# A change to a kernel

A Trainium2 kernel in raw Bass. Each change is traced through the code before it is run; then its result is given, and at the end why.

## The inputs

From the reference program:

~~~python
D_MODEL = 1024
BATCH = 1
SEQ = 256
DEPTH = 1
D_FF = 2816
PLE_DIM = 256
HG_HEADS = 4
HG_KDIM = 128
HG_VDIM = 128
HG_FDIM = HG_HEADS * HG_KDIM
HG_WIDTH = HG_HEADS * HG_VDIM
CHUNK = 64
MLA_HEADS = 4
Q_LORA = 256
KV_LORA = 128
NOPE_DIM = 128
ROPE_DIM = 64
V_DIM = 128
QK_DIM = NOPE_DIM + ROPE_DIM
MLA_WIDTH = MLA_HEADS * V_DIM
QBLOCK = 128
ROPE_THETA = 10000.0
MIX_WIDTH = HG_WIDTH + MLA_WIDTH
IN_SIZES = (HG_FDIM, HG_FDIM, HG_WIDTH, HG_WIDTH, Q_LORA, KV_LORA, ROPE_DIM)
IN_WIDTH = sum(IN_SIZES)
EPS = 1e-6
POOL_GROUPS = 4
POOL_WINDOWS = (2, 4, 8, 16)
POOL_GROUP_W = 128
POOL_W = POOL_GROUPS * POOL_GROUP_W
POOL_OUT_GROUP_W = D_MODEL // POOL_GROUPS
ATTN_HEADS = 16
HEAD_DIM = 64
ATTN_W = ATTN_HEADS * HEAD_DIM
Q_BLOCK = 128
N_BRANCH = 2
IN_W = POOL_W + 3 * ATTN_W + ATTN_HEADS + N_BRANCH * D_MODEL
PEER_HEADS = 8
N_KEYS = 128
N_EXPERTS = N_KEYS * N_KEYS
PEER_HALF = 128
PEER_KEY_DIM = 2 * PEER_HALF
PEER_TOPK = 16
TOK_CHUNK = 128
N_MOD = 6
def setup_inputs(seed=0):
    out = dict(first_inputs(seed))
    for name, value in second_inputs(seed + 1).items():
        if name != "x":
            out[name + "_2"] = value
    return out
def setup_inputs(seed=0):
    import zlib
    import numpy as np
    out = dict(_drawn_inputs(seed))
    spreads = {}
    factors = {'ln_ffn1': 4.16,
     'ln_mix': 2.889,
     'hg_out_norm': 4.942,
     'q_a_norm': 8.0,
     'kv_a_norm': 7.815,
     'ln_ffn2': 5.098,
     'ln_ple': 64.0,
     'norm1_g_2': 4.739,
     'pool_scale_2': 6.008,
     'norm2_g_2': 31.832,
     'final_g_2': 7.905}
    for name, (base, spread) in spreads.items():
        noise = np.random.default_rng([zlib.crc32(name.encode()), seed]).standard_normal(out[name].shape)
        drawn = base * np.exp(spread * noise) if base else spread * noise
        out[name] = __import__('jax').numpy.asarray(drawn.astype(out[name].dtype))
    for name, factor in factors.items():
        out[name] = (out[name] * factor).astype(out[name].dtype)
    return out
~~~

## The kernel

This version passes the check below. Parts that the changes do not touch are left out, as marked.

~~~python
from contextlib import ExitStack
import numpy as np
import concourse.bass as bass
from concourse import mybir
P = 128
T = 256
TB = T // P
D = 1024
C = D // P
FF = 2816
FC = FF // P
FB = FF // T
HH = 4
ROPE = 64
QK = 128 + ROPE
AH = 16
AD = 64
PH = 8
NK = 128
TK = 16
EPS = 1e-6
# ... lines 22 to 26 left out
MODS = 6 * D // T
# ... lines 28 to 32 left out
GROUPS = TK // GROUP
FEW = 4
DIAGS = 8
UNITS = PH * TB
# ... lines 37 to 57 left out
S_END = S_PQ + PH
# ... lines 59 to 77 left out
def pick_groups(j):
    sizes = [GROUP] * GROUPS if j < UNITS - 1 else [GROUP, 2, 2, 2, 2, 1, 1, 1, 1]
    return [(q, sum(sizes[:q]), size) for q, size in enumerate(sizes)]
def tensor_order():
    def weighs(first, upto):
        return [("weigh", g) for g in range(first, upto)]
    def queries(first, upto):
        return [("query", hd) for hd in range(first, upto)]
    return (queries(0, 4) + weighs(0, 8) + queries(4, 5) + weighs(8, 12) + queries(5, 6) + weighs(12, 16)
            + queries(6, 7) + weighs(16, 24) + queries(7, 8) + weighs(24, UNITS * TK))
def query_home(hd):
    return 6 + hd if hd < RAW else hd - RAW
def row_homes():
    homes = [(buffer, None) for buffer in range(PH, SLOTS)]
    for step, n in tensor_order():
        homes.append((query_home(n), ("queried", n + 2)) if step == "query" else (homes[n][0], ("weighed", n + 1)))
# ... lines 94 to 99 stand in the diff
    return f"landed_rows{buffer}", 16 * sum(b == buffer for b, _ in HOMES[:g + 1])
def columns(widths):
    at, out = 0, {}
    for name, width in widths:
        out[name] = (at, at + width)
        at += width
    return out, at
VEC, N_VEC = columns([("ffn1", C), ("mix", C), ("ffn2", C), ("ple", C), ("final1", C), ("norm1", C),
                      ("norm2", C), ("pool_scale", C), ("hg_norm", HH), ("q_a", 2), ("kv_a", 1),
                      ("lb", 2 * HH), ("c", C), ("b_mod", 6 * C), ("b_f", 1)])
CON, N_CON = columns([("ident", P), ("swap", ROPE), ("causal", 2 * P), ("iota", TK), ("inv_freq", 1),
                      ("is_value", 1), ("not_value", 1), ("sel_q", AH), ("sel_k", AH)])
SMALL, N_SMALL = columns([("w_q_up", 2 * HH * QK), ("w_kv_up", HH * 2 * P), ("w_ple", 2 * D),
                          ("w_pool", 4 * T)])
class Chain:
# ... lines 115 to 122 left out
    def apart(self):
        self.eng.sem_inc(self.waited, 1)
# ... lines 125 to 129 left out
def program(nc, a, out):
    with ExitStack() as ctx:
        sems = {}
        def S(name):
            if name not in sems:
                sems[name] = ctx.enter_context(nc.semaphore(name))
            return sems[name]
        def sb(name, shape, dt=F32):
            return ctx.enter_context(nc.sbuf_tensor(name, shape, dt))
        ps = ctx.enter_context(nc.psum_tensor("ps", [P, 8, 512], F32))
# ... lines 140 to 143 left out
        keys = sb("keys", [P, 2 * PH, P])
        with nc.sbuf_tensor("rows_l", [P, 2 * D], F32) as rows_l:
# ... lines 146 to 150 left out
        ones = sb("ones", [P, P])
        zeros = sb("zeros", [P, P])
# ... lines 153 to 157 left out
        lb = sb("lb", [P, 8, HH])
        sin = sb("sin", [ROPE, T])
        with nc.sbuf_tensor("rows_s", [P, 2 * D], F32) as rows_s:
# ... lines 161 to 165 left out
        rinv = sb("rinv", [P, 2 * TB])
        with nc.sbuf_tensor("rows_w", [P, 4, 2 * D], F32) as rows_w:
# ... lines 168 to 170 left out
        with nc.sbuf_tensor("rows_x", [P, 2, 2 * D], F32) as rows_x:
# ... lines 172 to 190 left out
        def K(name, rows=P):
            lo, hi = CON[name]
            return con[0:rows, lo:hi]
        ident = K("ident")
# ... lines 195 to 225 left out
        at = 0
# ... lines 227 to 236 left out
        gtrow, fgrow = small[:, PH * 512:PH * 512 + D], e["qT"]
        gtb = inv_count[:, :, :].rearrange("p g t -> p (g t)").rearrange("p (c t) -> p c t", c=C)
        rows_a = heads(e["rows"], 6)
        out_rows = h[:, :, :].rearrange("p c t -> p (c t)").rearrange("p (b n) -> p b n", b=TB)
        scores = small[:, 0:PH * 512].rearrange("p (h b n) -> p h b n", h=PH, b=TB)
        squares = scores[:, 0:4, 0, :]
# ... lines 243 to 259 left out
        def expert_rows(g):
            return buffer(HOMES[g][0])
        def diagonal(g):
            home = (silu, pT)[g % DIAGS // 4][:, :, :].rearrange("p c t -> p (c t)")
            return home[:, g % 4 * P:(g % 4 + 1) * P]
        def unit(j):
            few = e["few"][:, j % FEW * 96:(j % FEW + 1) * 96]
            return {"expo": few[:, 0:16], "total": few[:, 16:17], "less": few[:, 17:18], "inv": few[:, 18:19],
# ... lines 268 to 276 left out
        def _(sp):
            def row(src, at):
                return src[at, :, :] if isinstance(at, int) else src[bass.ds(at, 1), :, :].rearrange("a p n -> p (a n)")
            def load(slot, turn=0):
                r, src = slot % RAW, row(a["w"], turn + slot)
                if slot >= RAW:
                    for t in range(2):
                        name, n = low_part(2 * (slot - RAW) + t)
                        sp.wait_ge(S(name), turn + n)
                        if not isinstance(turn, int):
                            sp.sem_inc(S("sp_waited"), 1)
                sp.dma_start(ring[:, r, :], src).then_inc(S(f"landed{r}"), 16)
            def load_mod(j, turn=0):
                r, src = j % MOD_RING, row(a["wmod"], turn + j)
                if j >= MOD_RING or not isinstance(turn, int):
                    sp.wait_ge(S("mod_summed"), turn + (j - MOD_RING + 1))
                sp.dma_start(wm[:, r, :, :].rearrange("p k n -> p (k n)"), src
                             ).then_inc(S(f"mod_landed{r}"), 16)
            def load_later(i):
                if i in (0, 2, 4):
                    at = slice(i * N_SMALL // 6, (i + 2) * N_SMALL // 6)
                    sp.dma_start(small[:, at], a["small"][:, at]).then_inc(S("small_landed"), 16)
                if i == 1:
                    sp.dma_start(lev_mask[:, :, :], a["lev_mask"]).then_inc(S("small_landed"), 16)
                if i == 3:
                    sp.dma_start(inv_count[:, :, :].rearrange("p g t -> p (g t)"),
                                 a["inv_count"].partition_broadcast(P).rearrange("p a t -> p (a t)")
                                 ).then_inc(S("small_landed"), 16)
                if i == 5:
                    sp.dma_start(wf[:, :, :], a["wf"]).then_inc(S("small_landed"), 16)
                    sp.dma_start(pT[:, :, :], a["p"]).then_inc(S("p_landed"), 16)
                if i == 6:
                    sp.dma_start(keys[:, :, :], a["keys"]).then_inc(S("small_landed"), 16)
            def swiglu(slot, mod):
# ... lines 311 to 318 left out
                with sp.Fori(1, turns) as i:
# ... lines 320 to 328 left out
            for half in range(2):
                at = slice(half * C // 2, (half + 1) * C // 2)
                sp.dma_start(h[:, at, :], a["x"][:, at, :]).then_inc(S(f"x_landed{half}"), 16)
# ... lines 332 to 336 left out
            sp.wait_ge(S("tiles_done"), tiles_after(S_OUT))
# ... lines 338 to 340 left out
            def load_query(hd):
                sp.dma_start(buffer(query_home(hd)), row(a["w"], weight_slot(S_PQ + hd))
                             ).then_inc(S(f"query_landed{hd}"), 16)
            sp.wait_ge(S("attended"), 5)
            sp.wait_ge(S("low_x"), 7 * C)
            for hd in range(RAW, 2 * RAW):
                load_query(hd)
            for hd in range(RAW):
                load(weight_slot(S_PQ + hd))
            for hd in range(2 * RAW, PH):
                load_query(hd)
# ... lines 352 to 358 stand in the diff
            mm = nc.tensor.matmul
            def bank(n, turn=0):
                if n >= BANKS:
                    pe.wait_ge(S("banks_freed"), turn + (n - BANKS + 1))
                return n % BANKS
            def split_tile(tile, turn=0):
                name, n = low_part(tile)
# ... lines 366 to 385 left out
            def tokens(n):
# ... lines 387 to 392 left out
                for b in range(TB):
                    for k in range(C):
                        cols = slice(b * P, (b + 1) * P)
# ... lines 396 to 400 left out
            def modulation(n, turn=0):
                pe.wait_ge(S("mod_summed"), turn + (n + MOD_RING))
                for j in range(2 * MOD_RING):
                    to = ps[:, 7, 2 * n + j:2 * n + j + 1] if isinstance(turn, int) else \
                        ps[:, 7, bass.ds(turn * 2 + (2 * n + j), 1)]
                    last = mm(to, mod_sum[:, j // 2, (j % 2) * P:(j % 2 + 1) * P], ones[:, 0:1], start=True, stop=True)
                last.then_inc(S("mod_read"), 1)
            def keep_busy(n, bank):
                for _ in range(n):
                    mm(ps[:, bank, 3 * P:4 * P], ones[:, :], ones[:, :], start=True, stop=True, skip_group_check=True)
            def sums_of_tokens(bank, x, c):
                if c == 0:
                    mm(ps[:, bank, 0:T], zeros[:, :], ones[:, :].unsqueeze(1).to_broadcast([P, TB, P]), start=True,
                       stop=False, skip_group_check=True)
                for b in range(TB):
                    last = mm(ps[:, bank, b * P:(b + 1) * P], x[:, c, b * P:(b + 1) * P], ones[:, :], start=False,
                              stop=(c == C - 1), skip_group_check=True)
# ... lines 418 to 425 left out
            def spread(m):
                pe.wait_ge(S("root_inverted"), m + 1)
                for b in range(TB):
                    last = mm(ps[:, 4, T + b * P:T + (b + 1) * P], rinv[:, b:b + 1].to_broadcast([P, P]), ident,
                              start=True, stop=True, skip_group_check=True)
                last.then_inc(S("spread"), 1)
            def swiglu(n, mod, blocks_before, m, split_at):
# ... lines 433 to 436 left out
                with pe.Fori(1, turns) as i:
# ... lines 438 to 562 left out
            def latent_sums():
# ... lines 564 to 567 left out
                mm(to[:, 1, :], ones[:, :], csq[:, 2, :], start=True, stop=True).then_inc(S("latent_ready"), 1)
# ... lines 569 to 704 left out
            def fa_value(group):
                def value(hd):
                    head = 4 * group + hd
                    rows = slice((hd % 2) * AD, (hd % 2 + 1) * AD)
# ... lines 709 to 772 left out
            def query_weights(hd):
                if hd < RAW:
                    slot = weight_slot(S_PQ + hd)
                    pe.wait_ge(S(f"landed{slot % RAW}"), 16 * (slot // RAW + 1))
# ... lines 777 to 786 left out
            def first_query():
                w = query_weights(0)
                for b in range(TB):
                    cols = slice(b * P, (b + 1) * P)
                    for k in range(C):
                        if b == 0:
                            pe.wait_ge(S("shifted"), C + k + 1)
                        for t in range(2):
                            last = mm(ps[:, first_banks[b], t * P:(t + 1) * P], w[t][:, k, :], sq[:, k, cols],
                                      start=False, stop=(k == C - 1), skip_group_check=True)
# ... lines 797 to 808 left out
            def key_scores(hd):
                r = (S_PQ + hd) % BANKS
                pe.wait_ge(S("queries_copied"), hd + 2)
                for b in range(TB):
# ... lines 813 to 817 left out
            def turn_around(src, n):
# ... lines 819 to 821 left out
                elif turned == 1:
                    pe.wait_ge(S("banks_freed"), S_PQ + 1)
                else:
                    pe.wait_ge(S("turned_copied"), turned - 1)
                b, half = n // 2, n % 2
                for c in range(4):
                    last = nc.tensor.transpose(ps[:, 6 + turned % 2, c * P:(c + 1) * P],
                                               src[:, half * 4 + c, b * P:(b + 1) * P], ident)
                last.then_inc(S("turned"), 1)
                turned += 1
            def turn_residual():
                pe.wait_ge(S("banks_freed"), S_END)
                for b in range(TB):
                    for c in range(C):
                        last = nc.tensor.transpose(ps[:, 2 * b + c // 4, (c % 4) * P:(c % 4 + 1) * P],
                                                   h[:, c, b * P:(b + 1) * P], ident)
                last.then_inc(S("residual_turned"), 1)
            def weigh(acc, j, k, rows, first=False):
# ... lines 840 to 849 stand in the diff
            assert TK % SLOTS == 0 and TK % DIAGS == 0
            first_query()
            for step, n in tensor_order():
                if step == "weigh" and n < LOOPED * TK:
                    weigh(4, n // TK, n % TK, expert_rows(n), n == 0)
                    if n == 27:
                        key_scores(PH - 1)
# ... lines 857 to 863 left out
                if step == "query" and n >= 2:
                    query(n, lambda: key_scores(n - 1))
                    if n == 2:
                        for part in range(2, 4):
                            turn_around(sq, part)
            turn_residual()
            pe.wait_ge(S("turned_copied"), 6)
# ... lines 871 to 878 stand in the diff
            own = Chain(act, S("act_own"), S("act_waited"))
            act.dma_start(vec[:, :], a["vec"]).then_inc(S("vec_landed"), 16)
            act.dma_start(con[:, :], a["con"]).then_inc(S("con_landed"), 16)
            act.dma_start(posi[:, :], a["pos"].partition_broadcast(ROPE).rearrange("p a t -> p (a t)")
                          ).then_inc(S("pos_landed"), 16)
            def square(m, c):
                if m == 0:
# ... lines 886 to 892 left out
                scale = coef[:, 3 * C + c:3 * C + c + 1] if m == 4 else 1.0
                fn(sq[:, c, :], h[:, c, :], ACT.Square, scale=scale).then_inc(S("squared"), 1)
            def plain_square(c):
                fn(ga[:, c, :], h[:, c, :], ACT.Square).then_inc(S("plain_squared"), 1)
            def load_root():
                fn(std[:, 1, 4:5], eps[:, 0:1], ACT.Sqrt)
            def root(m):
                act.wait_ge(S("sum_ready"), m + 1)
                fn(std[:, 0, 0:TB], ps[:, 4, 0:T:P], ACT.Sqrt, bias=eps[:, 1:2] if m == 4 else eps[:, 0:1], scale=1.0 / D
# ... lines 902 to 913 left out
            def high(tile, turn=0):
                slot = tile // 2
                if tile % 2 == 0:
                    act.wait_ge(S(f"landed{slot % RAW}"), turn * (16 // RAW) + 16 * (slot // RAW + 1))
# ... lines 918 to 920 left out
                fn(whi[:, tile % TILES, :], ring[:, slot % RAW, at:at + TILE], ACT.Copy).then_inc(S("high_w"), 1)
# ... lines 922 to 930 left out
            def high_x(c, x=sq):
                fn(nh[:, c, :], x[:, c, :], ACT.Copy).then_inc(S("high_x"), 1)
# ... lines 933 to 945 left out
            def bounds_exp():
                act.wait_ge(S("lb_shifted"), 1)
                fn(lb[:, 2:4, :], lb[:, 0:2, :], ACT.Exp).then_inc(S("lb_exp"), 1)
            def sines():
                act.wait_ge(S("angle"), 1)
                own(fn(sin[:, :], ang[:, 0, :], ACT.Sin))
                fn(cos[:, :], ang[:, 0, :], ACT.Sin, scale=0.5).then_inc(S("sines"), 1)
            def gate(n, b, before, turn=0):
# ... lines 954 to 959 left out
                fn(gh[:, 2 * b:2 * b + 2, :] if isinstance(b, int) else gh[:, bass.ds(b * 2, 2), :],
                   silu[:, :, :], ACT.Copy).then_inc(S("high_gu"), 1)
# ... lines 962 to 998 left out
            fn(csq[:, 0:2, :], cq[:, 0:2, :], ACT.Square).then_inc(S("latent_squared"), 1)
# ... lines 1000 to 1002 left out
            fn(csq[:, 2, :], cq[:, 2, :], ACT.Square).then_inc(S("latent_squared"), 1)
# ... lines 1004 to 1014 left out
            fn(std[:, 1, :], ps[:, 6, T:2 * T], ACT.Sqrt, bias=eps[:, 0:1], scale=1.0 / P).then_inc(S("latent_copied"), 1)
# ... lines 1016 to 1032 left out
            fn(m["o"], ps[:, 0:2, :].rearrange("p b n -> p (b n)"), ACT.Copy).then_inc(S("hg_copied"), 1)
            act.wait_ge(S("hg_sums"), 1)
            fn(ostd[:, :, :].rearrange("p h t -> p (h t)"), ps[:, 2:4, :].rearrange("p b n -> p (b n)"), ACT.Sqrt,
               bias=eps[:, 0:1], scale=1.0 / P).then_inc(S("hg_std"), 1)
# ... lines 1037 to 1043 left out
            def turned_probs(n, prT):
# ... lines 1045 to 1047 left out
                fn(prT, ps[:, 5:8, :].rearrange("p b n -> p (b n)"), ACT.Copy).then_inc(S("probsT_copied"), 1)
# ... lines 1049 to 1085 left out
            fn(std[:, 1, 0:TB], ps[:, 7, 0:T:P], ACT.Sqrt, bias=eps[:, 0:1], scale=1.0 / D).then_inc(S("plain_std"), 1)
# ... lines 1087 to 1089 left out
            for dst, base in ((qp, S_IN2), (kp, S_IN2 + 4)):
                for j in range(4):
# ... lines 1092 to 1094 left out
                    copied(base + j, fn(dst[AD:P, 4 * j + 1:4 * j + 4:2, :], src[AD:P, :, :], ACT.Copy))
# ... lines 1096 to 1099 left out
            for j in range(4):
                product(S_IN2 + 8 + j)
                copied(S_IN2 + 8 + j, fn(v2[:, :, j * T:(j + 1) * T], pair((S_IN2 + 8 + j) % BANKS), ACT.Copy))
            def in2_out(j):
                slot = S_IN2 + 12 + j
                product(slot)
                if j < 2:
                    copied(slot, fn(up[:, 2 * j:2 * j + 2, 16:16 + T], pair(slot % BANKS), ACT.Copy))
# ... lines 1108 to 1144 left out
            def gate_exp(j):
                u = unit(j)
                act.wait_ge(S("chosen"), j + 1)
                fn(u["expo"], u["vals"][:, 32:48], ACT.Exp, bias=u["less"], accum_out=u["total"]
                   ).then_inc(S("gates_exp"), 1)
            def turned_out(to):
                nonlocal turned
                act.wait_ge(S("turned"), turned + 1)
                fn(to, ps[:, 6 + turned % 2, :], ACT.Copy).then_inc(S("turned_copied"), 1)
                turned += 1
            def first_out(b):
                act.wait_ge(S("queried"), b + 1)
                fn(qT[:, 0:2, b * P:(b + 1) * P], heads(ps[:, (S_PQ % BANKS, 5)[b], 0:T], 2), ACT.Copy
                   ).then_inc(S("queries_copied"), 1)
                act.wait_ge(S("key_scores"), b + 1)
                fn(scores[:, 0, b, :], ps[:, 6 + b, 0:T], ACT.Copy).then_inc(S(("first_copied", "banks_freed")[b]), 1)
            def query_out(hd):
# ... lines 1162 to 1164 left out
                fn(qT[:, hd % 2 * 2:hd % 2 * 2 + 2, :], pair((S_PQ + hd) % BANKS), ACT.Copy
                   ).then_inc(S("queries_copied"), 1)
            def scores_out(hd):
                act.wait_ge(S("key_scores"), hd + 2)
                fn(scores[:, hd, :, :].rearrange("p b n -> p (b n)"), ps[:, (S_PQ + hd) % BANKS, :], ACT.Copy
                   ).then_inc(S("banks_freed"), 1)
            def activate(j, q, first, size):
                u = unit(j)
                act.wait_ge(S("dotted"), j * TK + first + size)
# ... lines 1174 to 1176 left out
                for k in range(first, first + size):
                    g = j * TK + k
                    if g >= DIAGS:
                        act.wait_ge(S("weighed"), g - DIAGS + 1)
                    fn(diagonal(g), ident, ACT.Copy, scale=u["w"][:, k:k + 1]).then_inc(S("diagonals"), 1)
            def finish(b):
                if b == 1:
# ... lines 1184 to 1191 stand in the diff
                act.wait_ge(S("first_half"), b + 1)
                fn(lb[:, 6 + b, 0:1], lb[:, 4 + b, 1:2], ACT.Sqrt, bias=lb[:, 6 + b, 2:3], scale=1.0 / D
                   ).then_inc(S("last_std"), 1)
            act.wait_ge(S("banks_freed"), S_PQ)
            first_out(0)
            first_out(1)
# ... lines 1198 to 1200 left out
            for n in range(2):
                turned_out(gtrow[:, n * 512:(n + 1) * 512])
# ... lines 1203 to 1209 left out
            fn(lb[:, 7, 3:4], eps[:, 0:1], ACT.Gelu)
# ... lines 1211 to 1228 left out
            act.dma_start(fgrow, a["final_g"].partition_broadcast(P).rearrange("p a t -> p (a t)")
# ... lines 1230 to 1232 left out
            for j in range(LOOPED, UNITS):
                for q, first, size in pick_groups(j):
                    activate(j, q, first, size)
                if j + AHEAD < UNITS:
                    gate_exp(j + AHEAD)
                if j == PH + 1:
# ... lines 1239 to 1248 stand in the diff
            own = Chain(dve, S("dve_own"), S("dve_waited"))
            def cols(ap, n):
                return ap.unsqueeze(2).to_broadcast([ap.shape[0], ap.shape[1], n])
            def over(ap, n):
                return ap.unsqueeze(1).to_broadcast([ap.shape[0], n, ap.shape[1]])
            def inverse_std(m):
                dve.wait_ge(S("std_ready"), m + 1)
                v.reciprocal(rinv[:, 0:TB], std[:, 0, 0:TB]).then_inc(S("root_inverted"), 1)
# ... lines 1257 to 1279 left out
            def low_shifted(at, first):
                for c in range(C):
                    dve.wait_ge(S("high_x"), at * C + c + 1)
                    v.scalar_tensor_tensor(nl[:, c, :], sq[:, c, :], mod[:, first + c:first + c + 1],
                                           nh[:, c, :].bitcast(F32), ALU.add, ALU.subtract).then_inc(S("low_x"), 1)
# ... lines 1285 to 1290 left out
            def angles(part):
                if part == 0:
                    rows = V("lb", 0, 2 * HH).rearrange("p (r h) -> p r h", r=2)
                    own(v.tensor_tensor(lb[:, 4, :], rows[:, 0, :], rows[:, 1, :], ALU.max))
                    v.tensor_tensor(lb[:, 0:2, :], rows, over(lb[:, 4, :], 2), ALU.subtract).then_inc(S("lb_shifted"), 1)
# ... lines 1296 to 1300 left out
                    own(v.tensor_scalar(ang[:, 2, :], ang[:, 1, :], ROUND, None, ALU.add))
                else:
                    own(v.tensor_scalar(ang[:, 1, :], ang[:, 2, :], ROUND, None, ALU.subtract))
                    for part in TURN:
                        own(v.scalar_tensor_tensor(ang[:, 0, :], ang[:, 1, :], -part, ang[:, 0, :], ALU.mult, ALU.add))
                    v.tensor_scalar(ang[:, 0, :], ang[:, 0, :], HALF_TURN, -HALF_TURN, ALU.min, ALU.max
                                    ).then_inc(S("angle"), 1)
            def bounds():
                dve.wait_ge(S("sines"), 1)
                own(v.tensor_tensor(ang[:, 2, :], cos[:, :], cos[:, :], ALU.mult))
                own(v.tensor_scalar(cos[:, :], ang[:, 2, :], -2.0, 1.0, ALU.mult, ALU.add))
                dve.wait_ge(S("lb_exp"), 1)
                own(v.tensor_tensor(lb[:, 4, :], lb[:, 2, :], lb[:, 3, :], ALU.add))
                own(v.reciprocal(lb[:, 5, :], lb[:, 4, :]))
                own(v.tensor_tensor(lb[:, 0, :], lb[:, 2, :], lb[:, 5, :], ALU.mult))
                own(v.tensor_scalar(lb[:, 1, :], lb[:, 0, :], -1.0, 1.0, ALU.mult, ALU.add))
            def gated(n, b, before, turn=0):
# ... lines 1318 to 1322 left out
                at = slice(2 * b, 2 * b + 2) if isinstance(b, int) else bass.ds(b * 2, 2)
                v.tensor_tensor(gl[:, at, :], silu[:, :, :], gh[:, at, :].bitcast(F32), ALU.subtract
                                ).then_inc(S("low_gu"), 1)
            def weighted(j, pairs, turn=0, part=None):
# ... lines 1327 to 1333 left out
                for k in {None: range(1, C), 0: range(1, C // 2), 1: range(C // 2, C)}[part]:
                    own(v.scalar_tensor_tensor(to, wm[:, r, k, :], V("c", k), to, ALU.mult, ALU.add))
                if part in (None, 1):
                    dve.sem_inc(S("mod_summed"), 1)
# ... lines 1338 to 1357 left out
            def half_residual(slot, mod):
                turns = FB // 2
                for j in range(C):
                    product(slot + j)
                    v.scalar_tensor_tensor(h[:, j, :], ps[:, (slot + j) % BANKS, 0:T], 0.5, h[:, j, :], ALU.mult,
                                           ALU.add).then_inc(S("banks_freed"), 1)
# ... lines 1364 to 1371 left out
            dve.sem_inc(S("gain_squared"), 1)
# ... lines 1373 to 1393 left out
            def widen(n):
# ... lines 1395 to 1397 left out
                whole = src[:, 0:blocks].rearrange("p (n two) -> p n two", two=2)
# ... lines 1399 to 1403 left out
                dve.sem_inc(S("level_operands"), 1)
# ... lines 1405 to 1416 left out
            for n in range(2, LEVELS + 1):
# ... lines 1418 to 1422 left out
                if n >= 5:
# ... lines 1424 to 1429 left out
                    dve.sem_inc(S("rotated"), 1)
            dve.wait_ge(S("level_ready"), LEVELS + 2)
            v.tensor_copy(m["sc7"], ps[:, 4, :]).then_inc(S("scores_built"), 1)
            v.tensor_tensor(rot[0:ROPE, :, :], rot[0:ROPE, :, :], rt[0:ROPE, :, :], ALU.add).then_inc(S("rope_done"), 1)
# ... lines 1434 to 1445 left out
            def inverses(n, at):
                st = at["st"]
                for b in range(TB):
                    dve.wait_ge(S("probs_exp"), TB * n + b + 1)
# ... lines 1450 to 1478 left out
            for j in range(4):
# ... lines 1480 to 1486 left out
                dve.sem_inc(S("ple_added"), 1)
# ... lines 1488 to 1497 left out
            v.reciprocal(rinv[:, TB:2 * TB], std[:, 1, 0:TB]).then_inc(S("plain_inverted"), 1)
# ... lines 1499 to 1541 left out
            def branch(g):
# ... lines 1543 to 1545 left out
                v.tensor_tensor(gb[:, two, :], gb[:, two, :], ga[:, two, :], ALU.add).then_inc(S("branches"), 1)
            scale = float(AD) ** -0.5
# ... lines 1548 to 1561 left out
            logits(4, s, scale)
# ... lines 1563 to 1578 left out
            for j in range(4):
                product(S_OUT2 + j)
                for t in range(2):
                    c = 2 * j + t
                    ins = v.scalar_tensor_tensor(h[:, c, :], pair((S_OUT2 + j) % BANKS)[:, t, :],
                                                 mod[:, 2 * C + c:2 * C + c + 1], h[:, c, :], ALU.mult, ALU.add)
                ins.then_inc(S("banks_freed"), 1)
            modulated_norm(5, V("norm2", 0, C), 4 * C)
            v.tensor_tensor(gtb, cols(mod[:, 5 * C:6 * C], P),
                            ones[:, :].unsqueeze(1).to_broadcast([P, C, P]), ALU.mult).then_inc(S("gate_columns"), 1)
# ... lines 1589 to 1597 left out
            def choose_keys(j, p):
                head, b = j % PH, j // PH
# ... lines 1600 to 1605 left out
            def choose_pairs(j):
                u = unit(j)
                own(v.tensor_copy(work[:, 512:544], index))
                own(v.tensor_tensor(cand.rearrange("p (i j) -> p i j", i=TK), cols(u["vals"][:, 0:TK], TK),
                                    over(u["vals"][:, TK:2 * TK], TK), ALU.add))
                top16(cand, u["vals"][:, 32:48], index[:, 0:16], work[:, 256:512])
                v.tensor_scalar(u["less"], u["vals"][:, 32:33], -1.0, None, ALU.mult).then_inc(S("chosen"), 1)
            def choose_experts(j):
                own(v.tensor_scalar(index[:, 16:32], index[:, 0:16], TK - 1, None, ALU.bitwise_and))
                own(v.tensor_scalar(index[:, 0:16], index[:, 0:16], 4, None, ALU.logical_shift_right))
                own(v.tensor_copy(work[:, 544:576], index))
                hot = e["oh"].rearrange("p (k j) -> p k j", j=TK)
                own(v.tensor_tensor(hot, cols(work[:, 544:576], TK), over(iota, 2 * TK), ALU.is_equal))
                hot4 = e["oh"].rearrange("p (s k j) -> p s k j", s=2, j=TK)
                lists = work[:, 512:544].rearrange("p (s j) -> p s j", s=2).unsqueeze(2).to_broadcast([P, 2, TK, TK])
                own(v.tensor_tensor(hot4, hot4, lists, ALU.mult))
                own(v.tensor_reduce(work[:, 576:608], hot, AX, ALU.add))
                if j >= FEW:
                    dve.wait_ge(S("weighed"), (j - FEW + 1) * TK)
                v.scalar_tensor_tensor(unit(j)["index"], work[:, 576:592], float(NK), work[:, 592:608],
                                       ALU.mult, ALU.add).then_inc(S("indices"), 1)
            def choose(j, part):
                if j >= UNITS:
# ... lines 1629 to 1631 left out
                elif part == 2:
# ... lines 1633 to 1635 left out
            def dots(j, first, size):
                u = unit(j)
                for k in range(first, first + size):
                    g = j * TK + k
                    landed, n = rows_landed(g)
                    dve.wait_ge(S(landed), n)
                    own(v.tensor_tensor_reduce(out=e["junk"], in0=expert_rows(g)[:, 0:D], in1=h2[:, j // PH, :], scale=1.0,
                                               scalar=0.0, op0=ALU.mult, op1=ALU.add, accum_out=u["dots"][:, k:k + 1]))
                    dve.sem_inc(S("dotted"), 1)
            def weigh(j, q, first, size):
                u, at = unit(j), slice(first, first + size)
                if q == 0:
                    dve.wait_ge(S("gates_exp"), j + 1)
                    own(v.reciprocal(u["inv"], u["total"]))
# ... lines 1650 to 1668 stand in the diff
            def scaled_first():
                inverse(0)
# ... lines 1671 to 1684 stand in the diff
            choose(1, 1)
            choose(1, 2)
            dve.wait_ge(S("turned_copied"), 2)
            dots(0, 0, GROUP)
            weigh(0, 0, 0, GROUP)
            choose(1, 3)
            dots(0, GROUP, GROUP)
            weigh(0, 1, GROUP, GROUP)
            choose(AHEAD, 0)
            choose(AHEAD, 1)
            for j in range(UNITS):
                if j == PH:
                    dve.wait_ge(S("turned_copied"), 6)
                for q, first, size in pick_groups(j):
                    if j == 0 and q < 2:
                        continue
# ... lines 1701 to 1714 stand in the diff
            g = nc.gpsimd
            own = Chain(pool, S("pool_own"), S("pool_waited"))
            g.memset(eps[:, 0:1], EPS)
            g.memset(eps[:, 1:2], EPS * EPS)
            g.memset(zeros[:, :], 0.0)
            g.memset(ones[:, :], 1.0).then_inc(S("constants"), 2)
# ... lines 1721 to 1724 left out
            def swiglu(n):
                turns = FB // 2
                with pool.Fori(0, turns) as i:
# ... lines 1728 to 1746 left out
            pool.sem_inc(S("padded"), 1)
# ... lines 1748 to 1752 left out
            for dst, src, first, lag in ((s1, up, 0, 1), (s2, s1, 1, 2), (s4, s2, 1, 4), (s8, s4, 1, 8)):
                groups = dst.shape[1]
                own(g.tensor_tensor(dst[:, :, t0:t0 + T], src[:, first:first + groups, t0:t0 + T],
                                    src[:, first:first + groups, t0 - lag:t0 - lag + T], ALU.add))
# ... lines 1757 to 1764 left out
            def fetch(j, k):
                g = j * TK + k
# ... lines 1767 to 1770 left out
                    pool.wait_ge(S(freed[0]), freed[1])
                if home == SLOTS - 1 and not freed:
                    pool.wait_ge(S("turned"), 4)
                nc.gpsimd.indirect_dma_start(buffer(home), None, a["expert_uv"],
                                             bass.IndirectOffsetOnAxis(ap=unit(j)["index"][:, k:k + 1], axis=0)
                                             ).then_inc(S(f"landed_rows{home}"), 16)
# ... lines 1777 to 1782 stand in the diff
ROUND = float(1.5 * 2 ** 23)
def constants():
    con = np.zeros((P, N_CON), np.float32)
    def put(name, value, rows=P):
        con[:rows, CON[name][0]:CON[name][1]] = value
    put("ident", np.eye(P))
    swap = np.zeros((ROPE, ROPE))
    half = ROPE // 2
    for i in range(half):
        swap[i + half, i] = -1.0
        swap[i, i + half] = 1.0
    put("swap", swap, ROPE)
    tri = np.where(np.arange(P)[:, None] >= np.arange(P)[None, :], 0.0, NEG)
    put("causal", np.concatenate([np.zeros((P, P)), tri], 1))
    put("iota", np.arange(TK)[None, :])
    inv = (10000.0 ** (-np.arange(half, dtype=np.float64) / half)).astype(np.float32)
    put("inv_freq", np.concatenate([inv, inv])[:, None], ROPE)
    rows = np.arange(P) % 64
    put("is_value", (rows < AH)[:, None].astype(np.float32))
    put("not_value", ((rows >= AH) & (rows < 2 * AH))[:, None].astype(np.float32))
    put("sel_q", (rows[:, None] == AH + np.arange(AH)[None, :]).astype(np.float32))
    put("sel_k", (rows[:, None] == np.arange(AH)[None, :]).astype(np.float32))
    at = np.arange(P)
    masks = np.zeros((P, LEVELS + 1, P), np.int32)
# ... lines 1807 to 1812 left out
def kernel(**inputs):
# ... lines 1814 to 1826 left out
        both = [blocks(w[0]).reshape(FB, 2 * C, P, P) for w in (gate, up)]
        return np.stack(both, 1).reshape(-1, P, P)
    latent = np.concatenate([w_in[:, 2048:2496], np.zeros((D, 64), np.float32)], 1)
# ... lines 1830 to 1842 left out
    wf = np.zeros((D, 96), np.float32)
    b_f = np.zeros((P, 1), np.float32)
    for at in (0, 16, 64, 80):
        wf[:, at:at + AH] = f_cols
        b_f[at:at + AH, 0] = x["b_f_2"][0]
    table = {"ffn1": "ln_ffn1", "mix": "ln_mix", "ffn2": "ln_ffn2", "ple": "ln_ple", "final1": "ln_final",
             "norm1": "norm1_g_2", "norm2": "norm2_g_2", "pool_scale": "pool_scale_2", "hg_norm": "hg_out_norm",
             "q_a": "q_a_norm", "kv_a": "kv_a_norm", "lb": "hg_lb_logits", "c": "c_2", "b_mod": "b_mod_2"}
    vec = np.concatenate([b_f if n == "b_f" else by_feature(x[table[n]]) for n in VEC], 1)
    small = np.concatenate([slots(x["w_q_up"][0], HH * QK)[0], x["w_kv_up"][0], slots(x["w_ple_proj"][0], D)[0],
                            x["w_pool_2"][0].transpose(1, 0, 2).reshape(P, 4 * T)], 1)
    arrays = {
# ... lines 1855 to 1860 left out
        "keys": x["peer_sub_keys_2"][0].reshape(2 * PH, NK, P).transpose(2, 0, 1),
        "expert_uv": np.concatenate([x["peer_u_2"][0], x["peer_v_2"][0]], 1),
        "final_g": x["final_g_2"].reshape(1, D),
# ... lines 1864 to 1874 left out
~~~

## The check

Each version is built for the chip and then run in the instruction-level simulator with its race detector on. The run must end, and the outputs must be finite and agree with the reference within bounds. A version can fail by a data race, a semaphore race, a deadlock, NaN or inf, wrong values, a read of memory that it has not written, or a refusal by the build. The simulator fills memory that was never written with NaN and refuses most reads of bytes that still belong to an earlier tile.

## Change 1, to the kernel above

~~~diff
--- before.py
+++ after.py
@@ -94,6 +94,7 @@
     return homes[:UNITS * TK]
 HOMES = row_homes()
 LOOPED = 2
+LATE = 6
 assert all(HOMES[g][0] == HOMES[g - TK][0] for g in range((LOOPED + 1) * TK, UNITS * TK))
 def rows_landed(g):
     buffer = HOMES[g][0]
@@ -352,7 +353,7 @@
             sp.wait_ge(S("out_ready"), 1)
             sp.dma_start(out[0:P, :], out_rows[:, 0, :]).then_inc(S("stored"), 16)
             sp.wait_ge(S("out_ready"), 2)
-            sp.dma_start(out[P:T, 0:512], out_rows[:, 1, 0:512]).then_inc(S("stored"), 16)
+            sp.dma_start(out[P:T, 512:D], out_rows[:, 1, 512:D]).then_inc(S("stored"), 16)
             sp.wait_ge(S("stored"), 16 * 3)
         @block.tensor
         def _(pe):
@@ -840,10 +841,25 @@
                 pe.wait_ge(S("diagonals"), j * TK + (k + 1))
                 half = mm(ps[:, acc, :], diagonal(k), rows[:, D:D + 512], start=first, stop=False,
                           skip_group_check=True)
-                if k == TK - 1:
+                if k == (TK - 1 if acc == 4 else TK - LATE - 1):
                     half.then_inc(S("half_weighed"), 1)
                 mm(ps[:, acc + 1, :], diagonal(k), rows[:, D + 512:2 * D], start=first, stop=False,
                    skip_group_check=True).then_inc(S("weighed"), 1)
+            def weigh_late(k, rows):
+                for x in range(2):
+                    if x == 0:
+                        pe.wait_ge(S("diagonals"), (UNITS - 1) * TK + k + 1)
+                    pe.wait_ge(S("rows_scaled"), 2 * (k - TK + LATE) + x + 1)
+                    half = mm(ps[:, 2 + x, :], diagonal(k), rows[:, D + x * 512:D + (x + 1) * 512], start=False,
+                              stop=(k == TK - 1), skip_group_check=True)
+                    if x == 1:
+                        half.then_inc(S("weighed"), 1)
+                    elif k == TK - 1:
+                        half.then_inc(S("half_final"), 1)
+            def add_gated(x):
+                pe.wait_ge(S("summed"), 2 + x + 1)
+                mm(ps[:, 2 + x, :], ident, out_rows[:, 1, x * 512:(x + 1) * 512], start=False, stop=False,
+                   skip_group_check=True)
             def weigh_unit(acc, j, opens=False):
                 for k in range(TK):
                     weigh(acc, j, k, expert_rows(LOOPED * TK + k), opens and k == 0)
@@ -871,8 +887,16 @@
             with pe.Fori(LOOPED, PH) as j:
                 weigh_unit(4, j)
             weigh_unit(6, PH, opens=True)
-            with pe.Fori(PH + 1, 2 * PH) as j:
+            with pe.Fori(PH + 1, 2 * PH - 1) as j:
                 weigh_unit(6, j)
+            for k in range(TK):
+                rows = expert_rows((UNITS - 1) * TK + k)
+                if k < TK - LATE:
+                    weigh(6, UNITS - 1, k, rows)
+                else:
+                    weigh_late(k, rows)
+                if k in (TK - 4, TK - 3):
+                    add_gated(k - TK + 4)
         @block.scalar
         def _(act):
             fn = nc.scalar.activation
@@ -1184,8 +1208,14 @@
                     fn(lb[:, 7, 3:4], eps[:, 0:1], ACT.Sqrt)
                 for x in range(2):
                     at = slice(x * 512, (x + 1) * 512)
-                    act.wait_ge(S("summed"), 2 * b + x + 1)
-                    fn(squares[:, 2 * x:2 * x + 2, :], out_rows[:, b, at].rearrange("p (k n) -> p k n", k=2), ACT.Square,
+                    if b == 0:
+                        act.wait_ge(S("summed"), x + 1)
+                    elif x == 0:
+                        act.wait_ge(S("half_final"), 1)
+                    else:
+                        act.wait_ge(S("weighed"), UNITS * TK)
+                    whole = ps[:, 2 + x, :] if b else out_rows[:, 0, at]
+                    fn(squares[:, 2 * x:2 * x + 2, :], whole.rearrange("p (k n) -> p k n", k=2), ACT.Square,
                        accum_out=lb[:, 4 + b, x:x + 1]
                        ).then_inc(S("squares_summed"), 1)
                 act.wait_ge(S("squares_summed"), 2 * b + 2)
@@ -1239,10 +1269,10 @@
                     finish(0)
             finish(1)
             act.wait_ge(S("inverted"), 1)
-            act.wait_ge(S("gained"), 2)
-            fn(out_rows[:, 1, 512:D], e["junk"][:, 512:D], ACT.Copy, scale=lb[:, 7, 1:2]).then_inc(S("second_ready"), 1)
+            act.wait_ge(S("gained"), 1)
+            fn(out_rows[:, 1, 0:512], e["junk"][:, 0:512], ACT.Copy, scale=lb[:, 7, 1:2]).then_inc(S("second_ready"), 1)
             act.wait_ge(S("second_ready"), 1)
-            act.dma_start(out[P:T, 512:D], out_rows[:, 1, 512:D]).then_inc(S("stored"), 16)
+            act.dma_start(out[P:T, 0:512], out_rows[:, 1, 0:512]).then_inc(S("stored"), 16)
         @block.vector
         def _(dve):
             v = nc.vector
@@ -1650,19 +1680,28 @@
                 dve.wait_ge(S("gelu_ready"), j * GROUPS + q + 1)
                 v.scalar_tensor_tensor(u["w"][:, at], u["act"][:, at], u["inv"], u["expo"][:, at], ALU.mult, ALU.mult
                                        ).then_inc(S("weights"), 1)
-            def total(b):
+            def first_half(b):
+                dve.wait_ge(S("squares_summed"), 2 * b + 1)
+                v.tensor_scalar(lb[:, 6 + b, 2:3], lb[:, 4 + b, 0:1], 1.0 / D, EPS, ALU.mult, ALU.add
+                                ).then_inc(S("first_half"), 1)
+            def total_first():
                 for x in range(2):
                     at = slice(x * 512, (x + 1) * 512)
                     if x == 0:
-                        dve.wait_ge(S("half_weighed"), (b + 1) * PH)
+                        dve.wait_ge(S("half_weighed"), PH)
                     else:
-                        dve.wait_ge(S("weighed"), (b + 1) * PH * TK)
-                    own(v.tensor_tensor(e["junk"][:, at], ps[:, 4 + 2 * b + x, :], gtrow[:, at], ALU.mult))
-                    own(v.tensor_tensor(out_rows[:, b, at], e["junk"][:, at], ps[:, 2 * b + x, :], ALU.add))
+                        dve.wait_ge(S("weighed"), PH * TK)
+                    own(v.tensor_tensor(e["junk"][:, at], ps[:, 4 + x, :], gtrow[:, at], ALU.mult))
+                    own(v.tensor_tensor(out_rows[:, 0, at], e["junk"][:, at], ps[:, x, :], ALU.add))
                     dve.sem_inc(S("summed"), 1)
-                dve.wait_ge(S("squares_summed"), 2 * b + 1)
-                v.tensor_scalar(lb[:, 6 + b, 2:3], lb[:, 4 + b, 0:1], 1.0 / D, EPS, ALU.mult, ALU.add
-                                ).then_inc(S("first_half"), 1)
+                first_half(0)
+            def gated_last(x):
+                at = slice(x * 512, (x + 1) * 512)
+                if x == 0:
+                    dve.wait_ge(S("half_weighed"), 2 * PH)
+                else:
+                    dve.wait_ge(S("weighed"), UNITS * TK - LATE)
+                v.tensor_tensor(out_rows[:, 1, at], ps[:, 6 + x, :], gtrow[:, at], ALU.mult).then_inc(S("summed"), 1)
             def inverse(b):
                 dve.wait_ge(S("last_std"), b + 1)
                 own(v.reciprocal(lb[:, 6 + b, 1:2], lb[:, 6 + b, 0:1]))
@@ -1671,14 +1710,14 @@
                 v.scalar_tensor_tensor(out_rows[:, 0, :], out_rows[:, 0, :], lb[:, 6, 1:2], fgrow, ALU.mult, ALU.mult
                                        ).then_inc(S("out_ready"), 1)
             def scaled_last():
-                for x in range(2):
-                    at = slice(x * 512, (x + 1) * 512)
-                    own(v.tensor_tensor(e["junk"][:, at], out_rows[:, 1, at], fgrow[:, at], ALU.mult))
-                    dve.sem_inc(S("gained"), 1)
+                dve.wait_ge(S("half_final"), 1)
+                v.tensor_tensor(e["junk"][:, 0:512], ps[:, 2, :], fgrow[:, 0:512], ALU.mult).then_inc(S("gained"), 1)
+                first_half(1)
                 inverse(1)
                 dve.sem_inc(S("inverted"), 1)
-                v.tensor_scalar(out_rows[:, 1, 0:512], e["junk"][:, 0:512], lb[:, 7, 1:2], None, ALU.mult
-                                ).then_inc(S("out_ready"), 1)
+                dve.wait_ge(S("weighed"), UNITS * TK)
+                v.scalar_tensor_tensor(out_rows[:, 1, 512:D], ps[:, 3, :], lb[:, 7, 1:2], fgrow[:, 512:D], ALU.mult, ALU.mult
+                                       ).then_inc(S("out_ready"), 1)
             for part in range(GROUPS):
                 choose(0, part)
             choose(1, 0)
@@ -1701,14 +1740,15 @@
                     dots(j, first, size)
                     choose(j + AHEAD, q)
                     weigh(j, q, first, size)
+                    if j == UNITS - 1 and q in (4, 5):
+                        gated_last(q - 4)
                 if j == PH + 1:
                     dve.wait_ge(S("turned_copied"), 6)
                     dve.wait_ge(S("residual_turned"), 1)
                     dve.wait_ge(S("final_landed"), 16)
-                    total(0)
+                    total_first()
                 if j == PH + 2:
                     scaled_first()
-            total(1)
             scaled_last()
         @block.gpsimd
         def _(pool):
@@ -1777,6 +1817,14 @@
             for j in range(UNITS):
                 for k in range(TK):
                     fetch(j, k)
+            pool.wait_ge(S("turned_copied"), 4)
+            for k in range(TK - LATE, TK):
+                pick = (UNITS - 1) * TK + k
+                landed, n = rows_landed(pick)
+                pool.wait_ge(S(landed), n)
+                for x in range(2):
+                    half = expert_rows(pick)[:, D + x * 512:D + (x + 1) * 512]
+                    g.tensor_tensor(half, half, gtrow[:, x * 512:(x + 1) * 512], ALU.mult).then_inc(S("rows_scaled"), 1)
 TURN = (6.28125, 0.0019350051879882812, 3.01991598e-07)
 TURN_INV = float(1.0 / (2.0 * np.pi))
 HALF_TURN = 3.1415925
~~~

### Trace

1. Hunks, in order.
 - `LATE = 6`.
 - sp stores `out[P:T, 512:D]` instead of 0:512.
 - pe: `half_weighed` moves to k == 9 for acc 6. `weigh_late` puts picks 10..15 of the last unit into banks 2 and 3. `add_gated` adds `out_rows[:, 1]` there through `ident`. The Fori stops one unit earlier.
 - act: `finish(1)` squares banks 2 and 3, and the last copy takes half 0.
 - dve: `total` splits into `first_half`, `total_first` and `gated_last`; `scaled_last` reads banks 2 and 3.
 - pool: scales columns D:2D of six fetched rows by `gtrow`, incrementing `rows_scaled`.

2. Stores. sp waits `out_ready` 2, raised by DVE's `scalar_tensor_tensor` on 512:D, and stores 512:D. ACT writes 0:512, waits `second_ready`, and stores 0:512. Three stores give 48 on `stored`. The halves match.

3. Counts on `half_weighed`. Units 0..7 (acc 4) each increment at k = 15, giving 8; `total_first` waits `PH` = 8. Units 8..15 (acc 6) each increment at k = 9, giving 16 during the last unit; `gated_last(0)` waits 16. Later picks of that unit go to `ps[:, 2 + x, :]`, so bank 6 is final at that point. Bank 7 is final at `weighed` = 256 - 6 = 250, the second matmul of k = 9, and `gated_last(1)` waits exactly that. Matmuls complete in program order by the Trainium skill's TensorE page, so these counts hold.

4. Could the tail deadlock? The last unit's sizes are 4,2,2,2,2,1,1,1,1, so q = 3 covers k = 8,9, q = 4 covers 10,11 and q = 5 covers k = 12. DVE runs `gated_last(0)` after `weigh` of q = 4; it needs k = 9, whose weights came at q = 3. PE calls `add_gated(0)` after k = 12, needing `summed` 3, and `add_gated(1)` after k = 13, needing 4. DVE gives both by the end of q = 5, before waiting on any PE result beyond k = 9. `weigh_late` waits `diagonals` 251..256 and `rows_scaled` 1..12; pool needs only landed rows and `turned_copied` 4. No cycle is printed. `weighed` still gains one per pick (the x == 1 matmul), so 256 is reached.

5. Pool's rows. Each wait is `rows_landed(pick)`, the full count of that buffer's last fetch. Pool writes columns D:2D; `dots` reads `[:, 0:D]`, which is disjoint. PE waits `rows_scaled` 2*(k-10)+x+1, which follows pool's order, one per half. All operands are SBUF, legal for GpSimd. Is `gtrow` complete at `turned_copied` 4? ACT copies it in `for n in range(2): turned_out(gtrow...)`; `query` n == 2 turns sq parts 2 and 3. That fits gtrow being copies 3 and 4, though the connecting lines are left out.

6. `out_rows[:, 1]` aliases `h`. `gated_last` writes it in unit 15; DVE already waited `residual_turned` after unit 9, so PE's transposes have finished reading. ACT's final write to half 0 follows `inverted`, which follows all squares and hence `weighed` 256, after `add_gated`. DVE's write to half 1 also waits 256. Closed.

7. What do banks 2 and 3 hold when `weigh_late` begins? `turn_residual` issues, for b = 1, eight `nc.tensor.transpose(ps[:, 2 * b + c // 4, (c % 4) * P:(c % 4 + 1) * P], ...)`: c = 0..3 fill bank 2 at columns 0, 128, 256, 384; c = 4..7 fill bank 3 likewise. Before the change DVE only read those data, so the written bits did not matter. Now `weigh_late(10)` issues a matmul with `start=False` over all 512 columns, and its result depends on each column's bit.

8. The bits. These transposes pass no accumulate flag, and the earlier version needed them to overwrite the old products in those banks. The Trainium skill's PSUM page says a first-flag write clears the bits of the whole 2 KiB bank on the written quadrants, and that four 128×128 transposes packed into one bank, all with that flag, are harmless only because nothing accumulates. Taking that flag for each transpose:
 - c = 0 sets bits 0..127.
 - c = 1 clears the bank and sets 128..255.
 - c = 2 clears and sets 256..383.
 - c = 3 clears and sets 384..511.
 After four, data are right everywhere, but bits stand only on 384..511. Bank 3 is the same after c = 7.

9. Does any instruction reopen the bits without losing data? Between `turn_residual` and pick 250, the printed weighing writes banks 4,5 and 6,7. `add_gated` uses `start=False, stop=False` and comes after k = 12. No whole-bank opening of 2 or 3 appears. So at k = 10, columns 0..383 are overwritten by diagonal × scaled row, and only 384..511 add to the residual. k = 11..15 and `add_gated` then accumulate correctly onto a sum lacking the residual. For tokens 128..255, features 0..383 and 512..895 lose h. Squares and the final norm follow from that: finite, wrong.
 The open point is the flag that the transpose builder emits. The code itself treats clearing as bank-wide: `sums_of_tokens` opens both column blocks with one zeros matmul and then uses `start=False`.

10. Bank sharing at the end. `finish(1)` x = 0 waits `half_final` 1 and ACT reads `ps[:, 2, :]`; `scaled_last` waits the same `half_final` 1 and DVE reads `ps[:, 2, :]`. Nothing orders the two. The PSUM page counts simultaneous ACT and DVE reads of one bank and quadrant as a collision. Whether the detector reports two reads is not shown. Bank 3 differs: DVE's read follows `inverse(1)`, whose `last_std` wait follows ACT's squares. One operand of DVE's reads is in PSUM, which is legal.

11. Remaining places. `first_half(1)` waits `squares_summed` 3, and ACT's `last_std` waits `first_half` 2; ACT issues both squares before that, with no need of DVE. `junk` 0:512 is written after the last `dots`, and ACT reads it after `gained` 1. Closed.

12. Weighing. Two places stay open: the lost residual in banks 2 and 3, which happens on every schedule if the transposes open their banks, and the unordered pair of reads of bank 2, which matters only if read-against-read is reported. The first rests on stated written-bit rules and printed code, so wrong values are the likeliest outcome, with the bank conflict next.

Verdict before the run: it gives wrong values (chance of passing: 20 in 100).

### Result

The version failed with a data race.

~~~text
PsumBankConflict: PSUM bank conflict (core 0): Activation READ(ps) and the earlier DVE READ(ps) both use PSUM bank 2, partitions 0-31, and nothing orders them: the earlier instruction is DVE instruction #1727 and engine Activation is only synchronized with DVE instructions through #1726.
Prior Instruction I-11711 : DVE TensorTensor wait:S[half_final]>=1 out=[dt.float32@arena_set+15360:[[18608, 128], [1, 512]]] in=[dt.float32@ps_set+1024:[[4096, 128], [1, 512]], dt.float32@arena_set:[[18608, 128], [1, 512]]] op=AluOpType.mult  update:S[gained]++1
Current Instruction I-8460 : ACT Activation wait:S[half_final]>=1 out=[dt.float32@small_set:[[5632, 128], [512, 2], [1, 256]], dt.float32@lb_set+20:[[32, 128], [1, 1]]] in=[dt.float32@ps_set+1024:[[4096, 128], [1, 512]], 0, 1, 0] func=ActivationFunctionType.Square  update:S[squares_summed]++1
~~~

## Trying a fix

Step 10 found it: DVE's I-11711 and ACT's I-8460 both wait only `half_final` 1 and read bank 2, unordered. Placing `first_half(1)` first uses `squares_summed` 3, already waited. The run stopped before values, so steps 7 to 9's likely lost residual is mended too.

~~~diff
--- before.py
+++ after.py
@@ -835,6 +835,6 @@
                 for b in range(TB):
                     for c in range(C):
-                        last = nc.tensor.transpose(ps[:, 2 * b + c // 4, (c % 4) * P:(c % 4 + 1) * P],
-                                                   h[:, c, b * P:(b + 1) * P], ident)
+                        last = mm(ps[:, 2 * b + c // 4, (c % 4) * P:(c % 4 + 1) * P], h[:, c, b * P:(b + 1) * P], ident,
+                                  start=(c % 4 == 0), stop=(c % 4 == 3), skip_group_check=True)
                 last.then_inc(S("residual_turned"), 1)
             def weigh(acc, j, k, rows, first=False):
@@ -1711,7 +1711,7 @@
                                        ).then_inc(S("out_ready"), 1)
             def scaled_last():
+                first_half(1)
                 dve.wait_ge(S("half_final"), 1)
                 v.tensor_tensor(e["junk"][:, 0:512], ps[:, 2, :], fgrow[:, 0:512], ALU.mult).then_inc(S("gained"), 1)
-                first_half(1)
                 inverse(1)
                 dve.sem_inc(S("inverted"), 1)
~~~

ACT's square of bank 2 now completes before DVE reads that bank; ACT's next square uses bank 3, and no wait closes a cycle. The residual matmuls open each bank once, so all 512 columns keep their written bits when `weigh_late` accumulates. No semaphore count changes. The remaining risk is the rounding of identity matmuls in place of transposes, or a fault in the last stores, which the first run never reached; both look small. Chance of passing: 86 in 100.

The patched version passed the check.

The pass confirms the new order in `scaled_last` and that outputs agree; no chip run was made. The patch cures the reported fault. The remaining `half_final` wait there is redundant. No run tested the `turn_residual` hunk alone, so the lost residual is not proven; banks 0 and 1, which are not accumulated into, did not need it.

## Why change 1 failed

The deciding rule is on the Trainium skill's PSUM page: two engines that access one bank and quadrant at the same time collide, reads against reads included.

In the kernel before the change ACT squared `out_rows` in SBUF, and only DVE read banks 2 and 3 at the end, so there was no second reader to order.

A run on the chip would go wrong where the reads overlap: the page reports `PSUM_COLLISION`, status 1004 and wrong data from colliding reads.

The trace in hindsight. Step 10 had the pair, but left it with "Whether the detector reports two reads is not shown", and step 12 ranked it second. The check as printed does not name bank conflicts, so that sentence was true; but the PSUM page counts reads against reads as a collision, and the result shows that the detector reports one as a data race.

The false step is step 12, in its ranking and in saying that the pair of reads "matters only if read-against-read is reported": by the PSUM page overlapping reads collide on the chip, whatever the detector reports. The missing order was certain from the printed code. The conflict also comes during the run, ahead of any comparison of outputs, while the wrong-values fault rested on a flag of the transpose builder that step 9 itself called open.

The residual fault of steps 7 to 9 is neither confirmed nor refuted: the failing run stopped before outputs were compared, and the patched version removes the question. Its pass agrees with the reasoning on written bits without proving it.

To carry over. When a change makes a second engine access PSUM directly, check that something orders the two engines' accesses, reads or writes, wherever they share a bank and a 32-partition quadrant; two waits on the same producer count give no order, and reads collide with reads.
